# A change to a kernel

A Trainium2 kernel in raw Bass. Each change is traced through the code before it is run; then its result is given, and at the end why.

## The inputs

From the reference program:

~~~python
D_MODEL = 1024
BATCH = 1
SEQ = 256
DEPTH = 1
A_HEADS = 8
A_HEAD_DIM = 64
A_WIDTH = A_HEADS * A_HEAD_DIM
DILATED_PATTERNS = ((128, 1), (512, 4), (2048, 16))
BAND_BLOCK = 128
B_HEADS = 4
QK_NOPE_DIM = 128
QK_ROPE_DIM = 64
QK_HEAD_DIM = QK_NOPE_DIM + QK_ROPE_DIM
V_HEAD_DIM = 128
Q_LORA_RANK = 256
KV_LORA_RANK = 256
B_WIDTH = B_HEADS * V_HEAD_DIM
ROPE_THETA = 10000.0
Q_BLOCK = 128
MIX_WIDTH = A_WIDTH + B_WIDTH
IN_PROJ_WIDTH = 3 * A_WIDTH + Q_LORA_RANK + KV_LORA_RANK + QK_ROPE_DIM
NUM_BUCKETS = 32
MAX_DISTANCE = 2048
N_EXPERTS = 32
TOP_K = 4
D_FF = D_MODEL
SWIGLU_LIMIT = 7.0
SWIGLU_ALPHA = 1.702
EXPERT_BLOCK = 256
RMS_EPS = 1e-6
kernel_name = 'hybrid_dilated_mla_moe_block'
_drawn_inputs = setup_inputs
def setup_inputs(seed: int = 0) -> dict:
    key = jax.random.key(seed)
    ks = jax.random.split(key, 20)
    f32 = jnp.float32
    def nrm(k, shape, scale):
        return jax.random.normal(k, shape, f32) * scale
    def gain(k, shape):
        return 1.0 + 0.02 * jax.random.normal(k, shape, f32)
    L = DEPTH
    return {
        'x': nrm(ks[0], (BATCH, SEQ, D_MODEL), 1.0),
        'attn_norm_g': gain(ks[1], (L, D_MODEL)),
        'w_in': nrm(ks[2], (L, D_MODEL, IN_PROJ_WIDTH), D_MODEL ** -0.5),
        'a_q_norm_g': gain(ks[3], (L, A_HEAD_DIM)),
        'a_k_norm_g': gain(ks[4], (L, A_HEAD_DIM)),
        'rel_bias': nrm(ks[5], (NUM_BUCKETS, A_HEADS), 0.5),
        'q_a_norm_g': gain(ks[6], (L, Q_LORA_RANK)),
        'w_q_b': nrm(ks[7], (L, Q_LORA_RANK, B_HEADS * QK_HEAD_DIM), Q_LORA_RANK ** -0.5),
        'kv_a_norm_g': gain(ks[8], (L, KV_LORA_RANK)),
        'w_kv_b': nrm(ks[9], (L, KV_LORA_RANK, B_HEADS * (QK_NOPE_DIM + V_HEAD_DIM)), KV_LORA_RANK ** -0.5),
        'b_q_norm_g': gain(ks[10], (L, QK_HEAD_DIM)),
        'b_k_norm_g': gain(ks[11], (L, QK_HEAD_DIM)),
        'w_out': nrm(ks[12], (L, MIX_WIDTH, D_MODEL), MIX_WIDTH ** -0.5),
        'ffn_norm_g': gain(ks[13], (L, D_MODEL)),
        'router_w': nrm(ks[14], (L, D_MODEL, N_EXPERTS), D_MODEL ** -0.5),
        'router_b': nrm(ks[15], (L, N_EXPERTS), 0.01),
        'w_gate_up': nrm(ks[16], (L, N_EXPERTS, D_MODEL, 2 * D_FF), D_MODEL ** -0.5),
        'b_gate_up': nrm(ks[17], (L, N_EXPERTS, 2 * D_FF), 0.02),
        'w_down': nrm(ks[18], (L, N_EXPERTS, D_FF, D_MODEL), D_FF ** -0.5),
        'b_down': nrm(ks[19], (L, N_EXPERTS, D_MODEL), 0.02),
    }
def setup_inputs(seed=0):
    import zlib
    import numpy as np
    out = dict(_drawn_inputs(seed))
    spreads = {}
    factors = {'attn_norm_g': 3.108,
     'a_q_norm_g': 2.935,
     'a_k_norm_g': 6.662,
     'q_a_norm_g': 4.427,
     'b_q_norm_g': 3.984,
     'b_k_norm_g': 4.424,
     'b_gate_up': 5.194,
     'b_down': 21.341,
     'kv_a_norm_g': 3.209,
     'ffn_norm_g': 2.863,
     'router_b': 10.185}
    for name, (base, spread) in spreads.items():
        noise = np.random.default_rng([zlib.crc32(name.encode()), seed]).standard_normal(out[name].shape)
        drawn = base * np.exp(spread * noise) if base else spread * noise
        out[name] = jnp.asarray(drawn.astype(out[name].dtype))
    for name, factor in factors.items():
        out[name] = (out[name] * factor).astype(out[name].dtype)
    return out
~~~

## The kernel

This version passes the check below. Parts that the changes do not touch are left out, as marked.

~~~python
from contextlib import ExitStack
import numpy as np
import concourse.bass as bass
from concourse import mybir
F32 = mybir.dt.float32
BF16 = mybir.dt.bfloat16
I32 = mybir.dt.int32
ALU = mybir.AluOpType
ACT = mybir.ActivationFunctionType
AX = mybir.AxisListType.X
P = 128
SEQ, D = 256, 1024
TT = SEQ // P
KD = D // P
# ... lines 15 to 22 left out
EXPERTS, TOP_K, FF = 32, 4, 1024
# ... lines 24 to 29 left out
MAX_MORE = 16
MORE = MAX_MORE + 2
# ... lines 32 to 34 left out
NCHUNK, DCHUNK = 4, 2
# ... lines 36 to 38 left out
    before = np.triu(np.ones((P, P), np.float32), 1)
# ... lines 40 to 61 left out
class Steps:
    def __init__(self, sem, names):
        self.sem, self.names, self.next = sem, list(names), 0
# ... lines 65 to 67 left out
    def done(self, name, instruction):
        assert self.names[self.next] == name, (self.names[self.next], name)
        self.next += 1
        instruction.then_inc(self.sem, 1)
# ... lines 72 to 103 left out
def layer_kernel(nc, x, x_t, vectors, rope_gains, w_ck_rows, w_q_rows, w_v_rows, rel_bias, w_q_b, w_kv_b, w_out0, w_out1, router_w,
                 w_gate_up, b_gate_up, w_down, b_down, c_all, c_count, out):
    with ExitStack() as ctx:
        def sb(name, shape, dt=F32):
            return ctx.enter_context(nc.sbuf_tensor(name, shape, dt))
        def sem(name):
            return ctx.enter_context(nc.semaphore(name))
        ring = sb("ring", [P, 2 * KD * 2 * FF])
        dring = sb("dring", [P, 2 * KD * D])
        GU = [ring[:, b * KD * 2 * FF:(b + 1) * KD * 2 * FF].rearrange("p (k n) -> p k n", k=KD) for b in range(2)]
        DN = [dring[:, b * KD * D:(b + 1) * KD * D].rearrange("p (k n) -> p k n", k=KD) for b in range(2)]
        late = dring[:, KD * D:]
        xs = late[:, 4096:6144].rearrange("p (t n) -> p t n", t=TT)
        hn = sb("hn", [P, TT, D])
        work = sb("work", [P, 4352])
        ident = sb("ident", [P, P])[:, :]
        iota = sb("iota", [P, 64])[:, :]
        eye3 = sb("eye3", [P, EXPERTS])[:, :]
        b_gu = sb("b_gu", [P, HALF])[:, :]
        st = sb("st", [P, 128])
        rt = sb("rt", [P, 192])
        vecs = sb("vecs", [P, 64])
        gains, ffn_gain_pk, router_bias = vecs[:, 0:24], vecs[:, 24:32], vecs[:, 32:64]
# ... lines 127 to 133 stand in the diff
            w0 += n
            return work[:, w0 - n:w0]
        GT, y_flat, xe_flat, sel_flat, selG_flat, hT, gu_flat = (wcut(n) for n in (256, 1024, 1024, 256, 256, 512, 1024))
        assert w0 == 4352
        y_sb = y_flat.rearrange("p (h n) -> p h n", h=2)
        xeT = xe_flat.rearrange("p (k j) -> p k j", k=KD)
        sel = sel_flat.rearrange("p (t j) -> p t j", t=TT)
        selG = selG_flat.rearrange("p (t j) -> p t j", t=TT)
        y_end = [y_sb[:, n, :] for n in range(2)]
        GT_end = [GT, sel_flat]
        g_sb, u_sb = gu_flat[:, 0:512], gu_flat[:, 512:1024]
        sqw = work[:, 0:1280]
        zeros = y_flat[:, 0:HALF]
        rope_flat = work[:, 2304:2816]
        rs0 = rope_flat[:, 0:256].rearrange("p (h r) -> p h r", h=B_HEADS)
        rs1 = rope_flat[:, 256:512].rearrange("p (h r) -> p h r", h=B_HEADS)
        hT_last = xe_flat[:, 0:512]
        w_router = hT[:, 0:256].rearrange("p (k e) -> p k e", k=KD)
        k_rot = hT[:, 256:384].rearrange("p (t r) -> p t r", t=TT)
        rope_g = hT[:, 384:512]
        part_logits = [hT[:, 256 + t * P:256 + (t + 1) * P] for t in range(TT)]
        gq_rope, gk_rope = hT[:, 384:448], hT[:, 448:512]
        causal = gu_flat[:, 0:256]
        cos2 = gu_flat[:, 256:384].rearrange("p (t r) -> p t r", t=TT)
        sin2 = gu_flat[:, 384:512].rearrange("p (t r) -> p t r", t=TT)
        before, ones = gu_flat[:, 640:768], gu_flat[:, 768:896]
# ... lines 160 to 162 left out
        def chunks_of(g, chunks=NCHUNK, groups=GROUPS):
# ... lines 164 to 171 left out
        T = ring[:, KD * 2 * FF:]
# ... lines 173 to 190 left out
        counts = T[:, 512:512 + SEQ]
# ... lines 192 to 234 left out
        R = gu_flat
# ... lines 236 to 244 left out
        table = R[:, 480:480 + 3 * MORE]
        pairs = R[:, 560:561]
# ... lines 247 to 280 left out
        pe_steps, dve_steps, act_steps, pool_steps = sem("pe_steps"), sem("dve_steps"), sem("act_steps"), sem("pool_steps")
# ... lines 282 to 284 left out
        PE = Steps(pe_steps, list(first_done) + [n for n, _, _ in jobs[:-len(tail)] if n not in first_done] + list(tail_done) + ["cnt", "cum", "gateT", "table"])
        ACTS = Steps(act_steps,
                     ["sqx0", "sqx1"]
                     + [f"{n}{t}" for t in range(2) for n in ("pC", "pE", "pK", "sqc", "sqc_b", "sqe")]
                     + [f"{n}0" for n in ("qba", "qbb", "kva", "kvb", "sqq", "sqk", "pQ", "sqa")]
                     + [f"{n}1" for n in ("qba", "qbb", "kva", "kvb", "sqq", "sqk", "pQ", "sqa")]
                     + ["pV0"]
                     + [f"{n}{t}" for t in range(2) for n in ("tnk", "trq", "trk", "tak")]
                     + [f"e0{h}" for h in range(12)] + [f"e1{h}" for h in range(8)] + ["P00", "P01", "P02"]
                     + [f"e1{h}" for h in range(8, 12)] + ["pV1", "vA0", "P10", "P12", "P14", "vA1"]
                     + ["sq2_00", "sq2_10", "sq2_01", "hn0", "lgp0", "exp0", "sq2_11", "sq2_11r", "lgp1", "hn1a", "hn1", "exp1"])
        DVE = Steps(dve_steps,
                    ["busy"] + [f"xg{k}" for k in range(KD)] + ["rx0", "rx1", "ga", "gb", "rc0", "cT0", "rc1", "cT1"]
                    + [f"{n}{t}" for t in range(2) for n in ("sumq", "rq", "sumk", "addk", "rk", "sumA", "rAq", "rAk", "nscale", "kpe", "kscale")]
                    + [f"{n}{t}" for t in range(2) for n in ("tnq", "taq")]
                    + [f"s0h{h}" for h in range(0, 4)] + ["max00"] + [f"s0h{h}" for h in range(4, 8)] + ["max01"]
                    + [f"s0h{h}" for h in range(8, 12)] + ["max02"]
                    + [f"s1h{h}" for h in range(0, 4)] + ["max10", "rden0"] + [f"s1h{h}" for h in range(4, 8)] + ["max11", "rden10"]
                    + [f"s1h{h}" for h in range(8, 12)] + ["max12", "rden11", "n12", "n13", "vB0", "rden12", "n14", "n15"]
                    + ["P11", "P13", "P15", "vB1"]
                    + ["low", "low4", "first0"]
                    + ["oP00", "y_seed00", "oP10", "hT00", "y_seed10", "oP01", "hT10", "r20", "hT01", "y_seed01", "oP11", "lg0"]
                    + [f"{n}0" for n in ("max8_", "top", "rep", "mask", "nm1_")]
                    + ["oP11r", "hT11", "r2e", "hT11r", "r21", "posr0", "sel00", "lg1"]
                    + [f"{n}1" for n in ("max8_", "top", "rep", "mask", "nm1_")]
# ... lines 310 to 316 stand in the diff
                     + [f"{n}{t}" for t in range(2) for n in ("pc", "gk", "kc", "ks1", "ks2", "kadd")]
                     + [f"{n}{t}" for t in range(2) for n in ("gq", "qc", "qs1", "qs2", "qadd", "pq", "pk", "pa")]
                     + ["n00", "n01", "n02", "n10", "n11", "zero_G", "p20", "p21", "zero_y"])
        ld = {n: sem("ld_" + n) for n in ("xt0", "xt1", "xt4", "x0", "x1", "vecs", "rope_g", "ident", "const", "late", "wCE0", "wCK0", "wCK1", "wCK2", "wCK3", "wCK4",
# ... lines 321 to 326 stand in the diff
        select_steps, sel_ready, onehot_ready = sem("select_steps"), sem("sel_ready"), sem("onehot_ready")
        xet_done, xet_ready = sem("xet_done"), sem("xet_ready")
        xet_first_done, xet_first_ready = sem("xet_first_done"), sem("xet_first_ready")
        gu_begun, gu_first, gu_half = sem("gu_begun"), sem("gu_first"), sem("gu_half")
        gt_done, gt_ready, gt_right = sem("gt_done"), sem("gt_ready"), sem("gt_right")
        gate_ready, up_ready, upgate_ready = sem("gate_ready"), sem("up_ready"), sem("upgate_ready")
        sig_ready, h_ready = sem("sig_ready"), sem("h_ready")
        t_done, hT_ready = sem("t_done"), sem("hT_ready")
        y_ready, y_final, out_ready = sem("y_ready"), sem("y_final"), sem("out_ready")
        dn_last, y_left, y_right, out_dve = sem("dn_last"), sem("y_left"), sem("y_right"), sem("out_dve")
        LAST_DOWN = tuple((0, r, 2) for r in range(0, KD, 2)) + ((1, 0, 2), (1, 2, 2)) + tuple((1, r, 1) for r in range(4, KD))
        dn_last_loaded = [sem(f"dn_last_loaded{n}") for n in range(len(LAST_DOWN))]
        SEL_OPS = 4
        def fill(t, c, n=1):
            return t[:, c * (KD // NCHUNK):(c + n) * (KD // NCHUNK), :]
        def gu_dram(e, c, n=1):
            w = w_gate_up[e] if isinstance(e, int) else w_gate_up[bass.ds(e, 1)].rearrange("a d f -> (a d) f")
            return w.rearrange("(p k) f -> p k f", k=KD)[:, c * (KD // NCHUNK):(c + n) * (KD // NCHUNK), :]
        def dn_whole(e):
            w = w_down[e] if isinstance(e, int) else w_down[bass.ds(e, 1)].rearrange("a d f -> (a d) f")
            return w.rearrange("(p k) f -> p k f", p=P)
        def dn_dram(e, c):
            return dn_whole(e)[:, c * (KD // DCHUNK):(c + 1) * (KD // DCHUNK), :]
        def dn_fill(b, c):
            return DN[b][:, c * (KD // DCHUNK):(c + 1) * (KD // DCHUNK), :]
# ... lines 352 to 354 left out
        def _(sp):
# ... lines 356 to 399 left out
            def first_down(b, c, k0, n):
                sp.dma_start(dn_fill(b, c)[:, k0:k0 + n, :], dn_dram(b, c)[:, k0:k0 + n, :]).then_inc(dn_loaded[b], 16)
# ... lines 402 to 422 left out
            def expert(slot):
                if isinstance(slot, int):
                    return slot
                return sp.value_load(slot_e[0:1, bass.ds(slot, 1)], min_val=0, max_val=EXPERTS - 1)
            def fetch_first():
                e = [expert(b + 2) for b in range(2)]
                sp.wait_ge(gu_begun, 1)
                sp.dma_start(GU[0][:, 0, 0:FF], gu_dram(e[0], 0)[:, 0, 0:FF]).then_inc(gu_half, 16)
                for c in range(NCHUNK):
                    sp.wait_ge(gu_first, c + 1)
                    f0 = 0 if c else FF
                    sp.dma_start(fill(GU[0], c)[:, 0, f0:], gu_dram(e[0], c)[:, 0, f0:]).then_inc(gu_half, 16)
                    sp.wait_ge(gu_used, c + 1)
                    sp.dma_start(fill(GU[0], c)[:, 1:2, :], gu_dram(e[0], c)[:, 1:2, :]).then_inc(gu_loaded[0][c - c % 2], 16)
                for c in range(NCHUNK):
                    sp.wait_ge(gu_used, NCHUNK + c + 1)
                    sp.dma_start(fill(GU[1], c), gu_dram(e[1], c)).then_inc(gu_loaded[1][c - c % 2], 16)
                for n in range(2 * DCHUNK):
                    b, c = n // DCHUNK, n % DCHUNK
                    sp.wait_ge(dn_used, n + 1)
                    sp.dma_start(dn_fill(b, c), dn_dram(e[b], c)).then_inc(dn_loaded[b], 16)
            def fetch_second():
                for c in range(NCHUNK):
                    sp.wait_ge(gu_used, 2 * NCHUNK + c + 1)
                    sp.dma_start(fill(GU[0], c), gu_dram(4, c)).then_inc(gu_loaded[0][c - c % 2], 16)
                for c in range(0, NCHUNK, 2):
                    sp.wait_ge(gu_used, 3 * NCHUNK + c + 2)
                    sp.dma_start(fill(GU[1], c, 2), gu_dram(5, c, 2)).then_inc(gu_loaded[1][c], 16)
                sp.wait_ge(dn_used, 3 * DCHUNK)
                sp.dma_start(DN[0], dn_whole(4)).then_inc(dn_loaded[0], 16)
# ... lines 453 to 467 stand in the diff
                    for c in range(NCHUNK):
                        sp.wait_ge(gu_used, i * (2 * NCHUNK) + (b * NCHUNK + c + 1))
                        sp.dma_start(fill(GU[b], c), gu_dram(e[b], c)).then_inc(gu_last[b][c], 16)
                for n, (b, r, rows) in enumerate(LAST_DOWN):
                    c, k = r // 4, r % 4
                    if k == 0:
                        sp.wait_ge(dn_used, i * (2 * DCHUNK) + b * DCHUNK + c + 1)
                    sp.dma_start(dn_fill(b, c)[:, k:k + rows, :], dn_dram(e[b], c)[:, k:k + rows, :]).then_inc(dn_last_loaded[n], 16)
            fetch_first()
            sp.wait_ge(dve_steps, DVE.at("turns_less"))
# ... lines 478 to 485 stand in the diff
                    sp.wait_ge(out_dve if h == 0 else out_ready, t + 1)
                    half = slice(h * HALF, (h + 1) * HALF)
                    sp.dma_start(out[0, t * P:(t + 1) * P, half], y_out[:, t, half]).then_inc(st_out, 16)
            sp.wait_ge(st_out, 16 * 2 * TT)
        @block.tensor
        def _(pe):
            def begin(name):
                n = job_at[name]
                last_here = [m for m in range(n) if bank_at[m] == bank_at[n]][-1:]
                for m in last_here:
                    _, engine, step = jobs[m]
                    if engine == "dve":
                        pe.wait_ge(dve_steps, DVE.at(step))
                    else:
                        pe.wait_ge(act_steps, ACTS.at(step))
                return bank_of(name)
            def keep_busy(columns):
                nc.tensor.matmul(bank[7][:, 0:columns], zeros[:, 0:P], zeros[:, 0:columns], start=True, stop=True)
            pe.wait_ge(dve_steps, DVE.at("busy"))
            keep_busy(HALF)
            keep_busy(3 * P)
            def project(name, t, w, n):
# ... lines 508 to 573 left out
            def scores(t, even, odd):
# ... lines 575 to 579 left out
                for pair in zip(*(heads_of[n][1] for n in (even, odd))):
                    outs = [banks[place_of[t, h][0]][:, place_of[t, h][1] * nk:(place_of[t, h][1] + 1) * nk] for h in pair]
                    if pair[0] < A_HEADS:
                        for n, h, o in zip((even, odd), pair, outs):
                            r = slice(64 * (h % 2), 64 * (h % 2) + 64)
                            last[n] = nc.tensor.matmul(o, qTa[r, h // 2, t * P:(t + 1) * P], kTa[r, h // 2, 0:nk], start=True, stop=True)
                    else:
                        for h, o in zip(pair, outs):
                            nc.tensor.matmul(o, qTn[:, h - A_HEADS, t * P:(t + 1) * P], kTn[:, h - A_HEADS, 0:nk], start=True, stop=False)
                        for n, h, o in zip((even, odd), pair, outs):
# ... lines 590 to 754 left out
            def gate_up_piece(b, c):
                gate_up_rows(b, range(c * KD // NCHUNK, (c + 1) * KD // NCHUNK)).then_inc(gu_used, 1)
            def gate_up(i, b, pieces):
                for c in pieces:
                    if c % 2 == 0:
                        pe.wait_ge(gu_loaded[b][c], 48 if isinstance(i, int) else (i + (3 - b)) * 16)
                    pe.wait_ge(xet_ready, i * 2 + (1 if c < NCHUNK // 2 else 2))
                    gate_up_piece(b, c)
            def gate_up_first(b, pieces):
                for c in pieces:
                    pe.wait_ge(gu_loaded[b][c], 16)
                    gate_up_piece(b, c)
            def gate_up_last(i, b, pieces):
                for c in pieces:
                    pe.wait_ge(gu_last[b][c], 16)
                    pe.wait_ge(xet_ready, i * 2 + (1 if c < NCHUNK // 2 else 2))
                    gate_up_piece(b, c)
            def turn_hidden(n):
                pe.wait_ge(h_ready, n + 1)
                for c in range(4):
                    last = nc.tensor.transpose(ps_gate[:, c * P:(c + 1) * P], g_sb[:, c * P:(c + 1) * P], ident)
                last.then_inc(t_done, 1)
            def place_rows(i):
                pe.wait_ge(sel_ready, i * 2 + 1)
                pe.wait_ge(up_ready, i * 2 + 2)
# ... lines 780 to 787 stand in the diff
                            last = nc.tensor.matmul(down_of[b][64 * h:64 * h + 64, :], hT[:, o:o + SLOT], DN[b][:, c * 4 + k, h * HALF:(h + 1) * HALF],
                                                    start=c == 0 and k == 0, stop=c == DCHUNK - 1 and k == 3)
# ... lines 790 to 797 stand in the diff
                gather(range(0, 4)).then_inc(xet_done, 1)
                gather(range(4, KD)).then_inc(xet_done, 1)
                pe.wait_ge(hT_ready, i * 2 + 2)
                pe.wait_ge(xet_ready, i * 2 + 3)
                pe.wait_ge(y_ready, i * 2 + 2)
                pe.wait_ge(dn_loaded[1], dn_counts[1])
                down(1)
            def first_pair():
                def first_row(k, used):
                    if k % 2 == 0:
                        pe.wait_ge(gu_loaded[0][k // 2], 16)
                    gate_up_rows(0, range(k, k + 1)).then_inc(used, 1)
                pe.wait_ge(gu_loaded[0][0], 16)
                pe.wait_ge(xet_first_ready, 1)
                for u, used in ((0, gu_begun), (1, gu_first)):
                    half_row(0, 0, u).then_inc(used, 1)
                first_row(1, gu_used)
                pe.wait_ge(xet_first_ready, 2)
                first_row(2, gu_first)
                gather_first(range(4, 6), 1).then_inc(xet_done, 1)
                first_row(3, gu_used)
                pe.wait_ge(xet_ready, 1)
                first_row(4, gu_first)
                gather_first(range(6, KD), 1).then_inc(xet_done, 1)
                nc.tensor.matmul(cnt_ps, mask[:, 0, :], ones[:, 0:1], start=True, stop=False)
                PE.done("cnt", nc.tensor.matmul(cnt_ps, mask[:, 1, :], ones[:, 0:1], start=False, stop=True))
                first_row(5, gu_used)
                pe.wait_ge(dve_steps, DVE.at("x3"))
                PE.done("cum", nc.tensor.matmul(cum_ps, before[0:EXPERTS, 0:EXPERTS], extra[0:EXPERTS, :], start=True, stop=True))
                pe.wait_ge(xet_ready, 2)
                first_row(6, gu_first)
                pe.wait_ge(onehot_ready, 1)
                add_bias(0)
                pe.wait_ge(dve_steps, DVE.at("gate1"))
                for t in range(TT):
                    last = nc.tensor.transpose(gate_ps[:, t * P:(t + 1) * P], gate[:, t, :], ident)
                PE.done("gateT", last)
                pe.wait_ge(dve_steps, DVE.at("tE"))
                PE.done("table", nc.tensor.matmul(table_ps, ones[0:EXPERTS, :], table_in, start=True, stop=True))
                first_row(7, gu_used)
                pe.wait_ge(dve_steps, DVE.at("table"))
                pe.wait_ge(y_ready, 1)
                gate_up_first(1, range(0, 2))
                pe.wait_ge(onehot_ready, 2)
                add_bias(1)
                turn_hidden(0)
                gate_up_first(1, range(2, 4))
                pe.wait_ge(ld["b_dn"], 16)
# ... lines 846 to 852 stand in the diff
                gate_up(i, 0, range(2, 4))
                pe.wait_ge(y_ready, i * 2 + 1)
                scatter()
                gate_up(i, 1, range(0, 2))
                pe.wait_ge(onehot_ready, i * 2 + 2)
                add_bias(1)
# ... lines 859 to 865 stand in the diff
            def last_pair(i):
                gate_up_last(i, 0, range(0, 2))
                pe.wait_ge(onehot_ready, i * 2 + 1)
                add_bias(0)
                gate_up_last(i, 0, range(2, 4))
                pe.wait_ge(y_ready, i * 2 + 1)
                scatter()
                gate_up_last(i, 1, range(0, 2))
                pe.wait_ge(onehot_ready, i * 2 + 2)
                add_bias(1)
                turn_hidden(i * 2)
                gate_up_last(i, 1, range(2, 4))
                pe.wait_ge(hT_ready, i * 2 + 1)
                down_last(0, range(0, 6), ps_up, hT)
                turn_hidden(i * 2 + 1)
                place_rows(i)
                down_last(0, range(6, 8), ps_up, hT)
                pe.wait_ge(gt_ready, i + 1)
                pe.wait_ge(gt_right, 1)
                pe.wait_ge(hT_ready, i * 2 + 2)
                down_last(1, range(0, 4), ps_b, hT_last)
                for t in range(TT):
                    scatter_end(0, t, 0, HALF, 1)
                down_last(1, range(4, 8), ps_b, hT_last)
                for t in range(TT):
                    for q in range(2):
                        last = scatter_end(1, t, q * 256, (q + 1) * 256, 2 + q)
                    last.then_inc(y_final, 1)
            def scatter_end(n, t, c0, c1, copied):
                for h in range(2):
                    half, cols = slice(64 * h, 64 * h + 64), slice(c0, c1)
                    pe.wait_ge((y_left, y_right)[h], copied)
                    last = nc.tensor.matmul(y_acc[t][h][:, cols], GT_end[n][half, t * P:(t + 1) * P], y_end[n][half, cols],
                                            start=False, stop=n == 1, skip_group_check=True)
                return last
            def down_last(b, rows, ps, h_sb):
                for r in rows:
                    c, k = r // 4, r % 4
                    for n, (piece_b, piece_r, _) in enumerate(LAST_DOWN):
                        if (piece_b, piece_r) == (b, r):
                            pe.wait_ge(dn_last_loaded[n], 16)
                    o = k * P + c * SLOT
                    for h in range(2):
                        last = nc.tensor.matmul(ps[64 * h:64 * h + 64, :], h_sb[:, o:o + SLOT], DN[b][:, r, h * HALF:(h + 1) * HALF],
                                                start=r == 0, stop=r == KD - 1)
                if rows[-1] == KD - 1:
                    last.then_inc(dn_last, 1)
            first_pair()
# ... lines 914 to 922 stand in the diff
            def own(name):
                act.wait_ge(act_steps, ACTS.at(name))
            def square_x(t):
                act.wait_ge(ld[f"x{t}"], 16)
                ACTS.done(f"sqx{t}", nc.scalar.activation(sq[:, 0:D], xs[:, t, :], ACT.Square, scale=float(D) ** -0.5, accum_out=r_x[:, t:t + 1]))
                own(f"sqx{t}")
            def scaled(name, o, n, r):
                act.wait_ge(pe_steps, PE.at(name))
                ACTS.done(name, nc.scalar.activation(o, bank_of(name)[:, 0:n], ACT.Copy, scale=r))
            def first_parts(t):
                act.wait_ge(pool_steps, POOL.at(f"px{t}"))
                scaled(f"pC{t}", pr[:, t, C_COL:C_COL + CE_HALF], CE_HALF, r_x[:, t:t + 1])
                scaled(f"pE{t}", pr[:, t, C_COL + CE_HALF:IN_W], CE_HALF, r_x[:, t:t + 1])
                scaled(f"pK{t}", pr[:, t, 512:1024], 512, r_x[:, t:t + 1])
            def square_latent(t):
                own(f"pE{t}")
                for g, n in ((0, "sqc"), (1, "sqc_b")):
                    ACTS.done(f"{n}{t}", nc.scalar.activation(sq[:, 0:LORA], pr[:, t, C_COL + g * LORA:C_COL + (g + 1) * LORA], ACT.Square,
                                                              scale=float(LORA) ** -0.5, accum_out=r_c[:, t, g:g + 1]))
                    own(f"{n}{t}")
                ACTS.done(f"sqe{t}", nc.scalar.activation(sq[:, 0:ROPE], pr[:, t, KPE_COL:IN_W], ACT.Square, accum_out=s_kpe[:, t:t + 1]))
                own(f"sqe{t}")
            square_x(0)
            act.dma_start(rope_g, rope_gains[:, :]).then_inc(ld["rope_g"], 16)
            act.dma_start(counts, c_count[:, :]).then_inc(ld["bias"], 16)
# ... lines 948 to 1000 left out
            def square(t, g, part=None):
                name = f"{t}{g}r" if part else f"{t}{g}"
                act.wait_ge(dve_steps, DVE.at(f"oP{name}"))
                cols = slice(g * HALF, (g + 1) * HALF) if part is None else slice(g * HALF + part * 256, g * HALF + (part + 1) * 256)
                at = g + (part or 0)
                ACTS.done(f"sq2_{name}", nc.scalar.activation(hn[:, t, cols], xs[:, t, cols], ACT.Square, scale=float(D) ** -0.5,
# ... lines 1007 to 1045 left out
            def expert_rows(b, n):
                act.wait_ge(dn_used, (n + 1) * DCHUNK)
# ... lines 1048 to 1050 left out
            def pair_of_experts(i):
                sigmoid(0, i * 2)
                turned_hidden(i * 2, hT)
                sigmoid(1, i * 2 + 1)
                rows_placed(i)
                expert_rows(0, i * 2)
                turned_hidden(i * 2 + 1, hT)
                expert_rows(1, i * 2 + 1)
# ... lines 1059 to 1075 left out
            pair_of_experts(0)
            act.wait_ge(dve_steps, DVE.at("turns_less"))
            turns_less = act.value_load(turns[0:1, 0:1], min_val=EXPERTS // 2 - 1, max_val=(EXPERTS + MAX_MORE) // 2 - 1)
            with act.Fori(1, turns_less) as i:
                pair_of_experts(i)
            last_pair(turns_less)
        @block.vector
        def _(dve):
# ... lines 1084 to 1089 left out
            def mean(name, r, add, times):
                DVE.done(name, V.tensor_scalar(r, r, add, times, ALU.add, ALU.mult))
# ... lines 1092 to 1117 left out
            for t in range(TT):
                dve.wait_ge(act_steps, ACTS.at(f"sqk{t}"))
                DVE.done(f"sumq{t}", V.tensor_reduce(r_q[:, t, :], sqw[:, 0:768].rearrange("p (h n) -> p h n", h=4), AX, ALU.add))
                own(f"sumq{t}")
                mean(f"rq{t}", r_q[:, t, :], QK_DIM * EPS, 1.0)
                DVE.done(f"sumk{t}", V.tensor_reduce(r_k[:, t, :], sqw[:, 768:1280].rearrange("p (h n) -> p h n", h=4), AX, ALU.add))
                own(f"sumk{t}")
                DVE.done(f"addk{t}", V.tensor_scalar(r_k[:, t, :], r_k[:, t, :], s_kpe[:, t:t + 1], 1.0 / QK_DIM, ALU.add, ALU.mult))
# ... lines 1126 to 1128 left out
                DVE.done(f"sumA{t}", V.tensor_reduce(r_a[:, t, :], sq[:, 0:1024].rearrange("p (h n) -> p h n", h=16), AX, ALU.add))
# ... lines 1130 to 1148 left out
            def masked(t, m):
                nk = (t + 1) * P
                for h in range(4 * m, 4 * m + 4):
                    n, j = place_of[t, h]
                    r = r_a[:, t, h:h + 1] if h < 8 else r_q[:, t, h - 8:h - 7]
                    add = bias_a[:, h, SEQ - nk:SEQ] if h < 8 else causal[:, SEQ - nk:SEQ]
                    DVE.done(f"s{t}h{h}", V.scalar_tensor_tensor(prob[t][:, h, :], ps(n)[:, j * nk:(j + 1) * nk], r, add, ALU.mult, ALU.add))
# ... lines 1156 to 1184 left out
            def residual(t, g):
                part = xs[:, t, g * HALF:(g + 1) * HALF]
                DVE.done(f"oP{t}{g}", V.tensor_tensor(part, ps(f"oP{t}{g}"), part, ALU.add))
# ... lines 1188 to 1190 left out
            def residual_end(n):
                name, at = ("oP11r", 768) if n else ("oP11", HALF)
                part = xs[:, 1, at:D]
                DVE.done(name, V.tensor_tensor(part, ps(name)[:, 0:D - at], part, ALU.add))
            def mean2(t):
                dve.wait_ge(act_steps, ACTS.at(f"sq2_{t}1"))
                if t == 0:
                    DVE.done("r20", V.tensor_scalar(r_2[:, 0:1], ss_2[:, 0, 0:1], ss_2[:, 0, 1:2], EPS, ALU.add, ALU.add))
                else:
                    DVE.done("r2e", V.tensor_scalar(ss_early, ss_2[:, 1, 0:1], ss_2[:, 1, 1:2], EPS, ALU.add, ALU.add))
            def mean2_end():
                dve.wait_ge(act_steps, ACTS.at("sq2_11r"))
                own("r2e")
                DVE.done("r21", V.tensor_tensor(r_2[:, 1:2], ss_2[:, 1, 2:3], ss_early, ALU.add))
# ... lines 1205 to 1209 left out
            def logits(t):
                src = ps(f"lg{t}")
                dve.wait_ge(pool_steps, POOL.at(f"p2{t}"))
                DVE.done(f"lg{t}", V.scalar_tensor_tensor(lg[:, t, 0:EXPERTS], src[:, 0:EXPERTS], r_2[:, t:t + 1], router_bias[:, :],
                                                          ALU.mult, ALU.add))
# ... lines 1215 to 1229 left out
            def place(t):
                src = ps(f"rank{t}")
                own(f"mask{t}")
                DVE.done(f"posr{t}", V.scalar_tensor_tensor(pos[:, t, :], src[:, 0:EXPERTS], 1.0, mask[:, t, :], ALU.add, ALU.mult))
# ... lines 1234 to 1282 left out
            DVE.done("x1", V.tensor_scalar(extra[0:E], cnt[0:E], float(SLOT), None, ALU.is_gt))
            own("x1")
            DVE.done("x2", V.scalar_tensor_tensor(extra[0:E], cnt[0:E], 2.0 * SLOT, extra[0:E], ALU.is_gt, ALU.add))
            own("x2")
            DVE.done("x3", V.scalar_tensor_tensor(extra[0:E], cnt[0:E], 3.0 * SLOT, extra[0:E], ALU.is_gt, ALU.add))
            for t in range(TT):
# ... lines 1289 to 1291 left out
                DVE.done(f"gden{t}", V.tensor_reduce(g_den[:, t:t + 1], ex[:, t, :], AX, ALU.add))
                own(f"gden{t}")
                DVE.done(f"grd{t}", V.reciprocal(g_den[:, t:t + 1], g_den[:, t:t + 1]))
                own(f"grd{t}")
                DVE.done(f"gate{t}", V.tensor_scalar(gate[:, t, :], ex[:, t, :], g_den[:, t:t + 1], None, ALU.mult))
            dve.wait_ge(pe_steps, PE.at("cum"))
            DVE.done("cum", V.tensor_copy(cum[0:E], ps_b[0:E, 8:9]))
            own("cum")
            DVE.done("td", V.tensor_scalar(tdist, iota[0:E, 0:MORE], cum[0:E], 1.0, ALU.subtract, ALU.subtract))
            own("td")
            DVE.done("tge", V.tensor_scalar(tlow, tdist, 0.0, None, ALU.is_ge))
            DVE.done("tlt", V.tensor_scalar(table_in[:, 0:MORE], tdist, extra[0:E], None, ALU.is_lt))
            own("tlt")
            DVE.done("tA", V.tensor_tensor(table_in[:, 0:MORE], table_in[:, 0:MORE], tlow, ALU.mult))
            own("tA")
            DVE.done("tR", V.scalar_tensor_tensor(table_in[:, MORE:2 * MORE], tdist, 1.0, table_in[:, 0:MORE], ALU.add, ALU.mult))
            DVE.done("tE", V.tensor_scalar(table_in[:, 2 * MORE:3 * MORE], table_in[:, 0:MORE], row_id[0:E], None, ALU.mult))
            for t in range(TT):
                for b in range(2):
                    last = V.tensor_scalar(selG[:, t, b * SLOT:(b + 1) * SLOT], iota, pos[:, t, b:b + 1], gate[:, t, b:b + 1],
                                           ALU.is_equal, ALU.mult)
            last.then_inc(sel_ready, 1)
            dve.wait_ge(pe_steps, PE.at("table"))
            DVE.done("table", V.tensor_copy(table, ps_b[:, 64:64 + 3 * MORE]))
            own("table")
# ... lines 1317 to 1322 stand in the diff
            DVE.done("first_m", V.tensor_scalar(slot_first[:, EXPERTS:SLOTS], table[:, 0:MORE], -8.0 * SLOT, 8.0 * SLOT, ALU.mult, ALU.add))
            own("first_m")
            DVE.done("first", V.scalar_tensor_tensor(slot_first[:, EXPERTS:SLOTS], table[:, MORE:2 * MORE], float(SLOT), slot_first[:, EXPERTS:SLOTS], ALU.mult, ALU.add))
            def select():
                for t in range(TT):
                    for b in range(2):
                        last = V.tensor_scalar(sel[:, t, b * SLOT:(b + 1) * SLOT], iota, rel_pos[b][:, t:t + 1], None, ALU.is_equal)
                last.then_inc(sel_ready, 1)
                for t in range(TT):
                    for b in range(2):
                        last = V.tensor_scalar(selG[:, t, b * SLOT:(b + 1) * SLOT], iota, rel_pos[b][:, t:t + 1], slot_gate[b][:, t:t + 1],
                                               ALU.is_equal, ALU.mult)
                last.then_inc(sel_ready, 1)
            def hidden(b, n):
                dve.wait_ge(gu_used, (n + 1) * NCHUNK)
                V.tensor_scalar(g_sb, gate_of[b][:, :], LIMIT, None, ALU.min).then_inc(gate_ready, 1)
                V.tensor_scalar(u_sb, up_of[b][:, :], LIMIT, -LIMIT, ALU.min, ALU.max).then_inc(up_ready, 1)
                dve.wait_ge(gate_ready, n + 1)
                dve.wait_ge(up_ready, n + 1)
                V.scalar_tensor_tensor(u_sb, u_sb, 1.0, g_sb, ALU.add, ALU.mult).then_inc(upgate_ready, 1)
                dve.wait_ge(upgate_ready, n + 1)
                dve.wait_ge(sig_ready, n + 1)
                V.tensor_tensor(g_sb.rearrange("p (c q) -> p c q", c=4), gate_of[b][:, :].rearrange("p (q c) -> p c q", c=4),
                                u_sb.rearrange("p (q c) -> p c q", c=4), ALU.mult).then_inc(h_ready, 1)
            def pair_of_experts(i):
                for b in range(2):
                    hidden(b, i * 2 + b)
                dve.wait_ge(select_steps, (i + 1) * SEL_OPS)
                dve.wait_ge(gt_done, i + 1)
                select()
                for m in take_tokens():
                    dve.wait_ge(xet_done, (i + 1) * 2 + m)
            own("first")
            pair_of_experts(0)
            turns_less = dve.value_load(turns[0:1, 0:1], min_val=EXPERTS // 2 - 1, max_val=(EXPERTS + MAX_MORE) // 2 - 1)
            with dve.Fori(1, turns_less) as i:
                pair_of_experts(i)
            for b in range(2):
                hidden(b, turns_less * 2 + b)
            dve.wait_ge(gt_done, turns_less + 1)
# ... lines 1363 to 1374 left out
        def _(pool):
# ... lines 1376 to 1378 left out
            def rotate(kind, t, o, scratch, cos, sin):
# ... lines 1380 to 1383 left out
                return G.tensor_tensor(o, scratch[0], scratch[1], ALU.add)
# ... lines 1385 to 1392 left out
            POOL.done("bias", G.tensor_tensor(bias_a, bias_a, counts.unsqueeze(1).to_broadcast([P, A_HEADS, SEQ]), ALU.add))
# ... lines 1394 to 1432 left out
            def slot_expert(n):
                if isinstance(n, int):
                    return n
                return pool.value_load(slot_e[0:1, bass.ds(n, 1)], min_val=0, max_val=EXPERTS - 1)
# ... lines 1437 to 1442 left out
            def pair_of_experts(i):
                for b in range(2):
                    select(b, i * 2 + (b + 2))
                for b in range(2):
                    e = slot_expert(i * 2 + (b + 2))
                    pool.wait_ge(gu_used, i * (2 * NCHUNK) + (b + 1) * NCHUNK)
                    G.tensor_copy(onehot[:, b, :], eye3[:, bass.ds(e, 1)].to_broadcast([P, SLOT])).then_inc(onehot_ready, 1)
            pool.wait_ge(dve_steps, DVE.at("first"))
            pair_of_experts(0)
            turns_less = pool.value_load(turns[0:1, 0:1], min_val=EXPERTS // 2 - 1, max_val=(EXPERTS + MAX_MORE) // 2 - 1)
            with pool.Fori(1, turns_less) as i:
                pool.wait_ge(sel_ready, i * 2 + 1)
                pair_of_experts(i)
# ... lines 1456 to 1474 left out
~~~

## The check

Each version is built for the chip and then run in the instruction-level simulator with its race detector on. The run must end, and the outputs must be finite and agree with the reference within bounds. A version can fail by a data race, a semaphore race, a deadlock, NaN or inf, wrong values, a read of memory that it has not written, or a refusal by the build. The simulator fills memory that was never written with NaN and refuses most reads of bytes that still belong to an earlier tile.

## Change 1, to the kernel above

~~~diff
--- before.py
+++ after.py
@@ -127,7 +127,7 @@
         onehot = sb("onehot", [P, 2, SLOT])
         minus_half = sb("minus_half", [P, 1])
         slot_e = sb("slot_e", [1, SLOTS], I32)
-        turns = sb("turns", [1, 2], I32)
+        turns = sb("turns", [1, 4], I32)
         w0 = 0
         def wcut(n):
             nonlocal w0
@@ -310,7 +310,7 @@
                     + ["posr1", "sel01", "y_seed11", "cnt", "x1", "x2", "x3"]
                     + [f"{n}{t}" for t in range(2) for n in ("gm", "gden", "grd", "gate")]
                     + ["cum", "td", "tge", "tlt", "tA", "tR", "tE"]
-                    + ["table", "pairsum", "turns_fetch", "turns_less",
+                    + ["table", "pairsum", "turns_fetch", "turns_plain", "turns_less",
                        "slots_e", "main_e", "first_m", "first"])
         POOL = Steps(pool_steps,
                      ["half", "px0", "px1", "bias"]
@@ -321,6 +321,7 @@
                                           "wCK6", "wQ", "wV", "lora", "bias", "router", "wout0", "wout1", "b_gu", "b_dn")}
         st_out = sem("st_out")
         gu_loaded = [[sem(f"gu_loaded{b}{c}") for c in range(NCHUNK)] for b in range(2)]
+        dn_half = [sem(f"dn_half{c}") for c in range(DCHUNK)]
         dn_loaded = [sem(f"dn_loaded{b}") for b in range(2)]
         gu_last = [[sem(f"gu_last{b}{c}") for c in range(NCHUNK)] for b in range(2)]
         gu_used, dn_used = sem("gu_used"), sem("dn_used")
@@ -453,15 +454,21 @@
                 for c in range(DCHUNK):
                     sp.wait_ge(dn_used, 3 * DCHUNK + c + 1)
                     sp.dma_start(dn_fill(1, c), dn_dram(5, c)).then_inc(dn_loaded[1], 16)
-            def fetch(i):
+            def fetch(i, down_pieces=1):
                 e = [expert(i * 2 + (b + 2)) for b in range(2)]
                 for b in range(2):
                     for c in range(0, NCHUNK, 2):
                         sp.wait_ge(gu_used, i * (2 * NCHUNK) + (b * NCHUNK + c + 2))
                         sp.dma_start(fill(GU[b], c, 2), gu_dram(e[b], c, 2)).then_inc(gu_loaded[b][c], 16)
-                for b in range(2):
-                    sp.wait_ge(dn_used, i * (2 * DCHUNK) + (b + 1) * DCHUNK)
-                    sp.dma_start(DN[b], dn_whole(e[b])).then_inc(dn_loaded[b], 16)
+                if down_pieces == 1:
+                    sp.wait_ge(dn_used, i * (2 * DCHUNK) + DCHUNK)
+                    sp.dma_start(DN[0], dn_whole(e[0])).then_inc(dn_loaded[0], 16)
+                else:
+                    for c in range(DCHUNK):
+                        sp.wait_ge(dn_used, i * (2 * DCHUNK) + (c + 1))
+                        sp.dma_start(dn_fill(0, c), dn_dram(e[0], c)).then_inc(dn_half[c], 16)
+                sp.wait_ge(dn_used, i * (2 * DCHUNK) + 2 * DCHUNK)
+                sp.dma_start(DN[1], dn_whole(e[1])).then_inc(dn_loaded[1], 16)
             def fetch_last(i):
                 e = [expert(i * 2 + (b + 2)) for b in range(2)]
                 for b in range(2):
@@ -478,8 +485,10 @@
             turns_fetch = sp.value_load(turns[0:1, 1:2], min_val=EXPERTS // 2 - 2, max_val=(EXPERTS + MAX_MORE) // 2 - 2)
             sp.wait_ge(dve_steps, DVE.at("main_e"))
             fetch_second()
-            with sp.Fori(2, turns_fetch) as i:
+            turns_plain = sp.value_load(turns[0:1, 2:3], min_val=EXPERTS // 2 - 3, max_val=(EXPERTS + MAX_MORE) // 2 - 3)
+            with sp.Fori(2, turns_plain) as i:
                 fetch(i)
+            fetch(turns_plain, DCHUNK)
             fetch_last(turns_fetch)
             for t in range(TT):
                 for h in range(2):
@@ -780,8 +789,10 @@
                 for t in range(TT):
                     last = nc.tensor.transpose(ps_b[:, t * P:(t + 1) * P], selG[:, t, :], ident)
                 last.then_inc(gt_done, 1)
-            def down(b):
+            def down(b, halves=False):
                 for c in range(DCHUNK):
+                    if halves:
+                        pe.wait_ge(dn_half[c], 16)
                     for k in range(4):
                         o = k * P + c * SLOT
                         for h in range(2):
@@ -790,8 +801,11 @@
                     last.then_inc(dn_used, 1)
             def down_both(i, dn_counts):
                 pe.wait_ge(hT_ready, i * 2 + 1)
-                pe.wait_ge(dn_loaded[0], dn_counts[0])
-                down(0)
+                if dn_counts[0] is None:
+                    down(0, halves=True)
+                else:
+                    pe.wait_ge(dn_loaded[0], dn_counts[0])
+                    down(0)
                 turn_hidden(i * 2 + 1)
                 pe.wait_ge(gt_ready, i + 1)
                 pe.wait_ge(sel_ready, i * 2 + 2)
@@ -846,7 +860,7 @@
                 scatter()
                 place_rows(0)
                 down_both(0, (64, 80))
-            def pair_of_experts(i):
+            def pair_of_experts(i, dn_counts):
                 gate_up(i, 0, range(0, 2))
                 pe.wait_ge(onehot_ready, i * 2 + 1)
                 add_bias(0)
@@ -859,7 +873,7 @@
                 turn_hidden(i * 2)
                 gate_up(i, 1, range(2, 4))
                 place_rows(i)
-                down_both(i, (96, 112) if isinstance(i, int) else ((i + 5) * 16, (i + 7) * 16))
+                down_both(i, dn_counts)
             cnt_ps, cum_ps, table_ps = ps_b[0:EXPERTS, 0:1], ps_b[0:EXPERTS, 8:9], ps_b[:, 64:64 + 3 * MORE]
             gate_ps = ps_a[0:EXPERTS, 0:SEQ]
             pe.wait_ge(ld["b_gu"], 16)
@@ -914,9 +928,11 @@
             pe.wait_ge(gu_half, 16 * (NCHUNK + 1))
             pe.wait_ge(dve_steps, DVE.at("turns_less"))
             turns_less = pe.value_load(turns[0:1, 0:1], min_val=EXPERTS // 2 - 1, max_val=(EXPERTS + MAX_MORE) // 2 - 1)
-            pair_of_experts(1)
-            with pe.Fori(2, turns_less) as i:
-                pair_of_experts(i)
+            pair_of_experts(1, (96, 112))
+            turns_fetch = pe.value_load(turns[0:1, 1:2], min_val=EXPERTS // 2 - 2, max_val=(EXPERTS + MAX_MORE) // 2 - 2)
+            with pe.Fori(2, turns_fetch) as i:
+                pair_of_experts(i, ((i + 5) * 16, (i + 7) * 16))
+            pair_of_experts(turns_fetch, (None, (turns_fetch + 7) * 16))
             last_pair(turns_less)
         @block.scalar
         def _(act):
@@ -1317,6 +1333,7 @@
             DVE.done("pairsum", V.tensor_reduce(pairs[0:1], table[0:1, 0:MORE].rearrange("p (s two) -> p two s", two=2)[:, 0, :], AX, ALU.add))
             own("pairsum")
             DVE.done("turns_fetch", V.tensor_scalar(turns[0:1, 1:2], pairs[0:1], float(EXPERTS // 2 - 2), None, ALU.add))
+            DVE.done("turns_plain", V.tensor_scalar(turns[0:1, 2:3], pairs[0:1], float(EXPERTS // 2 - 3), None, ALU.add))
             DVE.done("turns_less", V.tensor_scalar(turns[0:1, 0:1], pairs[0:1], float(EXPERTS // 2 - 1), None, ALU.add))
             DVE.done("slots_e", V.tensor_copy(slot_e[0:1, EXPERTS:SLOTS], table[0:1, 2 * MORE:3 * MORE]))
             DVE.done("main_e", V.tensor_copy(slot_e[0:1, 0:EXPERTS], expert_id[0:1, :]))
~~~

### Trace

1. The hunks, in order.
 - `turns` grows from [1, 2] to [1, 4] I32.
 - The DVE step list gains "turns_plain" between "turns_fetch" and "turns_less".
 - New semaphores `dn_half[0]` and `dn_half[1]`.
 - SP `fetch(i, down_pieces=1)` can load `DN[0]` in two halves on `dn_half[c]`. `DN[1]` stays one DMA on `dn_loaded[1]`.
 - The SP loop ends at `turns_plain`, followed by `fetch(turns_plain, DCHUNK)` and then `fetch_last(turns_fetch)`.
 - PE `down(b, halves)` can wait `dn_half[c]` before each half.
 - `down_both` chooses that form when `dn_counts[0] is None`.
 - PE `pair_of_experts` receives its counts as an argument.
 - The PE loop runs over 2..turns_fetch-1, followed by one pair at `turns_fetch`, then `last_pair(turns_less)`.
 - DVE writes `turns[0:1, 2:3]` with pairs + 13.

2. Space and names. `turns` grows by 8 bytes on its partition row. The visible allocations are ring 131072, dring 65536, hn 8192, work 17408, ident 512, iota 256, eye3 128, b_gu 2048, st 512, rt 768, vecs 256, onehot 512, minus_half 4, and slot_e about 200. They sum to 227404 bytes, plus 16 for `turns`, giving 227420. The trn2 partition has 229376 active bytes, so about 1.9 KiB remains over what is printed. The kernel already exceeds the figure that reserves descriptor scratch, so that reserve is evidently not what bounds this build. Further allocations in left-out lines are not visible, and eight bytes are a slight risk. The printed semaphores come to about 88, and two more stay below the 256 on the core, of which some are reserved.

3. Is the new turn count written before it is read? DVE waits `own("pairsum")`, then issues turns_fetch, turns_plain, turns_less, slots_e, main_e. The name list has the same order, so the assert in `done` holds. The write is one [1,1] element at byte offset 8, aligned for int32, on partition 0 like its input. SP reads `turns[0:1, 2:3]` after `sp.wait_ge(dve_steps, DVE.at("main_e"))`, which counts past turns_plain. VectorE is strict FIFO per the Trainium skill's PSUM page, and every step increments on completion. PE reads `turns[0:1, 1:2]` after waiting for turns_less, two steps beyond turns_fetch. Both reads are covered.

4. Bounds. With pairs 0..8 the values are plain 13..21, fetch 14..22, less 15..23. The declared ranges are 16-3..24-3, 16-2..24-2 and 16-1..24-1, and they match. The largest slot in `fetch(turns_plain)` is 21*2+3 = 45, and in `fetch_last` it is 22*2+3 = 47. `slot_e` holds 32+18 = 50 entries, judging by the 3*MORE table copied into EXPERTS:SLOTS. Neither read leaves it.

5. Do SP and PE agree on which pair uses halves? `fetch(i)` loads the weights of pair i+1. Take pairs = 0. SP runs fetch_first (for pair 1), fetch_second (pair 2), fetch(2)..fetch(12) (pairs 3..13), fetch(13, 2) (pair 14), and fetch_last(14) (pair 15). PE runs pair 0, pair 1, loop pairs 2..13, pair 14 with None, and last_pair(15). The halved load meets the halved wait. With pairs = 8 the halved load is fetch(21) and its user is pair 22, so they agree again. ACT, DVE and Pool loop 1..turns_less-1 unchanged, which includes pair 14.

6. Counts on `dn_loaded[0]`. Pair 0 waits 64. fetch_first adds two pieces, giving 96 for pair 1, which is now passed explicitly. fetch_second adds one, giving 112 = (2+5)*16 for pair 2. fetch(2) gives 128 = (3+5)*16. fetch(12) gives 288 = (13+5)*16. Nothing waits on it afterwards, so the missing increment from fetch(13) is not awaited by anyone in the printed lines.

7. Counts on `dn_loaded[1]`. Pair 0 is 80, pair 1 is 112. fetch_second adds two halves, giving 144 = (2+7)*16. fetch(2) gives 160 for pair 3. fetch(13) gives 336 = (14+7)*16, and pair 14 waits `(turns_fetch + 7) * 16` = 336. Exact.

8. Gate/up counts for the peeled pair. `turns_fetch` is a loaded value, not a Python int, so `gate_up` takes `(i + (3 - b)) * 16`. For b=0, the even c counters hold 16+32+32 = 80 at pair 2, equal to 5*16. For b=1 they hold 16+32+16 = 64, equal to 4*16. Each later fetch adds 16, including fetch(13), so pair 14 sees 272 and 256, the values it requests. `pair_of_experts(1, ...)` still carries an int and uses 48.

9. May the half-loads overwrite rows still being read? `fetch(13, 2)` waits dn_used >= 13*4 + c + 1, i.e. 53 for half 0 and 54 for half 1. PE raises dn_used twice in `down(0)` and twice in `down(1)` per pair, so pairs 0..12 give 52. The 53rd increment sits on the last matmul of pair 13's half 0, and matmuls complete in program order. Half 0 is free then, and the 54th increment frees half 1. `dn_fill(0, c)` covers rows 4c..4c+3, exactly the rows `down` reads for that c. The old condition for `DN[1]`, dn_used >= 56, is preserved.

10. Could pair 14 read before landing, or could a semaphore be met ambiguously? PE waits `dn_half[c] >= 16`, each semaphore receives exactly one DMA of 16, and the full 16 means the data landed. There is no second DMA on either, so mixed completion counts cannot arise. Both halves have their own wait before their matmuls. A wait between c=0 and c=1 leaves the accumulation flags intact: start only at c==0,k==0, stop at the end.

11. The subsequent overwrite. `fetch_last(14)` waits dn_used >= 14*4 + b*2 + c + 1 when k == 0. For DN[0] half 0 that is 57, raised by pair 14's first half after it had waited `dn_half[0]`. Half 1 similarly needs 58. The write after write is thus ordered through PE. The gate/up refill waits 14*8 + ... , reached during pair 14.

12. Can SP and PE block each other? SP in fetch(13) issues the GU loads of pair 14 while PE is in pair 13. Then it waits 53, 54 and 56, all raised in pair 13, whose weights came from fetch(12). PE in pair 14 needs only DMAs already issued. SP's fetch_last then needs pair 14's progress, and last_pair needs fetch_last. There is no cycle. The earlier wait values 53 and 54 come before 56 in SP's order, so nothing is held up.

13. Operand and call forms. The half DMA with a register expert repeats the form in `fetch_first`. `first_pair` still passes (64, 80), so it takes the else branch. All visible PE calls of `pair_of_experts` pass two arguments. Added live registers are one value on SP and one on PE; the Trainium skill does not say how many are available, and the printed body needs few.

14. Weighing. No count, index or order disagrees. The riskiest new access is the half write into `DN[0]` and its use at pair turns_fetch. It is closed by `sp.wait_ge(dn_used, i * (2 * DCHUNK) + (c + 1))` on one side and `pe.wait_ge(dn_half[c], 16)` on the other. What remains is allocator or register pressure outside the print. The forecast is that the version passes.

Verdict before the run: it passes the check (chance of passing: 91 in 100).

### Result

The version passed the check.

## Why change 1 passed

A near version failed with a semaphore race:

~~~text
SemaphoreRace: PE (I-1683) waits for semaphore $139 dn_loaded0 >= 304, which can be met by SP (I-328) (incremented it to 304) and also by SP (I-336) (incremented it to 320): on hardware the wait may pass after either.
~~~

From that version to this one (the hunks that bear on the fault; 5 others are left out):

~~~diff
--- before.py
+++ after.py
@@ -322,4 +322,5 @@
         st_out = sem("st_out")
         gu_loaded = [[sem(f"gu_loaded{b}{c}") for c in range(NCHUNK)] for b in range(2)]
+        dn_half = [sem(f"dn_half{c}") for c in range(DCHUNK)]
         dn_loaded = [sem(f"dn_loaded{b}") for b in range(2)]
         gu_last = [[sem(f"gu_last{b}{c}") for c in range(NCHUNK)] for b in range(2)]
@@ -454,18 +455,18 @@
                     sp.wait_ge(dn_used, 3 * DCHUNK + c + 1)
                     sp.dma_start(dn_fill(1, c), dn_dram(5, c)).then_inc(dn_loaded[1], 16)
-            def fetch(pair, down_pieces=1):
-                e = [expert(pair * 2 + b) for b in range(2)]
+            def fetch(i, down_pieces=1):
+                e = [expert(i * 2 + (b + 2)) for b in range(2)]
                 for b in range(2):
                     for c in range(0, NCHUNK, 2):
-                        sp.wait_ge(gu_used, pair * (2 * NCHUNK) + ((b - 2) * NCHUNK + c + 2))
+                        sp.wait_ge(gu_used, i * (2 * NCHUNK) + (b * NCHUNK + c + 2))
                         sp.dma_start(fill(GU[b], c, 2), gu_dram(e[b], c, 2)).then_inc(gu_loaded[b][c], 16)
                 if down_pieces == 1:
-                    sp.wait_ge(dn_used, pair * (2 * DCHUNK) - DCHUNK)
+                    sp.wait_ge(dn_used, i * (2 * DCHUNK) + DCHUNK)
                     sp.dma_start(DN[0], dn_whole(e[0])).then_inc(dn_loaded[0], 16)
                 else:
                     for c in range(DCHUNK):
-                        sp.wait_ge(dn_used, pair * (2 * DCHUNK) + (c + 1 - 2 * DCHUNK))
-                        sp.dma_start(dn_fill(0, c), dn_dram(e[0], c)).then_inc(dn_loaded[0], 16)
-                sp.wait_ge(dn_used, pair * (2 * DCHUNK))
+                        sp.wait_ge(dn_used, i * (2 * DCHUNK) + (c + 1))
+                        sp.dma_start(dn_fill(0, c), dn_dram(e[0], c)).then_inc(dn_half[c], 16)
+                sp.wait_ge(dn_used, i * (2 * DCHUNK) + 2 * DCHUNK)
                 sp.dma_start(DN[1], dn_whole(e[1])).then_inc(dn_loaded[1], 16)
             def fetch_last(i):
@@ -788,8 +790,8 @@
                     last = nc.tensor.transpose(ps_b[:, t * P:(t + 1) * P], selG[:, t, :], ident)
                 last.then_inc(gt_done, 1)
-            def down(b, counts):
+            def down(b, halves=False):
                 for c in range(DCHUNK):
-                    if c < len(counts):
-                        pe.wait_ge(dn_loaded[b], counts[c])
+                    if halves:
+                        pe.wait_ge(dn_half[c], 16)
                     for k in range(4):
                         o = k * P + c * SLOT
@@ -800,5 +802,9 @@
             def down_both(i, dn_counts):
                 pe.wait_ge(hT_ready, i * 2 + 1)
-                down(0, dn_counts[:-1])
+                if dn_counts[0] is None:
+                    down(0, halves=True)
+                else:
+                    pe.wait_ge(dn_loaded[0], dn_counts[0])
+                    down(0)
                 turn_hidden(i * 2 + 1)
                 pe.wait_ge(gt_ready, i + 1)
@@ -923,7 +930,8 @@
             turns_less = pe.value_load(turns[0:1, 0:1], min_val=EXPERTS // 2 - 1, max_val=(EXPERTS + MAX_MORE) // 2 - 1)
             pair_of_experts(1, (96, 112))
-            with pe.Fori(3, turns_less) as next_pair:
-                pair_of_experts(next_pair - 1, ((next_pair + 4) * 16, (next_pair + 6) * 16))
-            pair_of_experts(turns_less - 1, ((turns_less + 4) * 16, (turns_less + 5) * 16, (turns_less + 6) * 16))
+            turns_fetch = pe.value_load(turns[0:1, 1:2], min_val=EXPERTS // 2 - 2, max_val=(EXPERTS + MAX_MORE) // 2 - 2)
+            with pe.Fori(2, turns_fetch) as i:
+                pair_of_experts(i, ((i + 5) * 16, (i + 7) * 16))
+            pair_of_experts(turns_fetch, (None, (turns_fetch + 7) * 16))
             last_pair(turns_less)
         @block.scalar
~~~

The riskiest place is the halved load of `DN[0]`. SP may issue both halves before PE waits for either. With pair 14 as the peeled pair, SP waits `dn_used` 53 and 54, both raised while PE is still in pair 13.

In the near version both halves incremented `dn_loaded[0]`. Eleven loop fetches after `fetch_second` leave it at 288, and the halves bring it to 304 and 320. PE waited `(turns_less + 4) * 16`, which is 304 for `turns_less` = 15, before reading half 0. This is the wait the message names. Nothing stops the second DMA from being in flight at that wait, so its increments can help meet 304 while half 0 is incomplete.

The passing version gives each half its own counter: `.then_inc(dn_half[c], 16)`, met by `pe.wait_ge(dn_half[c], 16)`. Each counter receives exactly one DMA, so 16 has one meaning.

The shared `dn_loaded[0]` stays sound for whole loads. The next DMA on it waits for a `dn_used` value that PE raises only after its own `dn_loaded[0]` wait.

The message applies the rule: a wait must not be open to an increment that it did not count and that is ordered neither after the wait nor after the increments it counted. The DMA page of the Trainium skill agrees and asks for one semaphore per in-flight slot. A stale read by the near version on a chip was not run.

The trace in hindsight. The forecast was right. Step 10 decided it: each `dn_half[c]` gets "exactly one DMA of 16", so mixed completion counts cannot arise. Step 9 supplied the other side: 53 and 54 free the two halves of `DN[0]`.

Recounted, 288 and 336 on `dn_loaded`, 272 and 256 on `gu_loaded`, and 57 and 58 for the last refill all hold. Step 13 is false in one sentence: `fetch_first` calls `expert(b + 2)` with a Python int, which `expert` returns unchanged, so its half DMA has no register expert. The printed precedent for `dn_dram` with a register expert is in `fetch_last`. The verdict does not depend on this.

Step 2 rested on left-out allocations and on an inference about descriptor scratch. Step 4 inferred 50 slots, and step 13 left register pressure open. The pass settles that this build accepts the space and registers.

To carry over. When one awaited DMA is split into pieces with a wait before each piece, check whether the later piece can be issued with nothing ordering it after the consumer's first wait or after the earlier piece's completion. If it can, a partial count on one shared semaphore does not identify which piece landed, and giving each piece its own cures that.
